# A change to a kernel

A Trainium2 kernel in Tile. Each change is traced through the code before it is run; then its result is given, and at the end why.

## The inputs

From the reference program:

~~~python
D_MODEL = 1024
BATCH = 1
SEQ = 1024
DEPTH = 2
DEC_BATCH = 1
DEC_SEQ = 32
PAST_LEN = 256
CHUNK = 64
N_A_LAYERS = DEPTH // 2
N_B_LAYERS = DEPTH - N_A_LAYERS
A_EXPAND = 128
A_HEADS = D_MODEL // A_EXPAND
A_DK = A_EXPAND
A_DV = D_MODEL // A_HEADS
B_HEAD_DIM = 64
B_Q_HEADS = D_MODEL // B_HEAD_DIM
B_KV_HEADS = 4
B_GROUP = B_Q_HEADS // B_KV_HEADS
WINDOW = 128
WIN_CHUNKS = WINDOW // CHUNK
D_FF = -(-8 * D_MODEL // (3 * 256)) * 256
ROPE_THETA = 10000.0
NORM_EPS = 1e-6
kernel_name = "hgrn2_yoco_swa_sink_stream_step"
F32 = jnp.float32
_drawn_inputs = setup_inputs
def setup_inputs(seed: int = 0) -> dict:
    key = jax.random.key(seed)
    ks = jax.random.split(key, 24)
    nrm = jax.random.normal
    D = D_MODEL
    QW = B_Q_HEADS * B_HEAD_DIM
    KVW = B_KV_HEADS * B_HEAD_DIM
    return {
        "x_prompt": nrm(ks[0], (BATCH, SEQ, D), F32),
        "x_sample": nrm(ks[1], (DEC_BATCH, DEC_SEQ, D), F32),
        "state_hgrn": 0.5 * nrm(ks[2], (N_A_LAYERS, DEC_BATCH, A_HEADS, A_DK, A_DV), F32),
        "cache_k": nrm(ks[3], (DEC_BATCH, WINDOW, B_KV_HEADS, B_HEAD_DIM), F32),
        "cache_v": nrm(ks[4], (DEC_BATCH, WINDOW, B_KV_HEADS, B_HEAD_DIM), F32),
        "norm_mix_pre": 1.0 + 0.05 * nrm(ks[5], (DEPTH, D), F32),
        "norm_mix_post": 1.0 + 0.05 * nrm(ks[6], (DEPTH, D), F32),
        "norm_ffn_pre": 1.0 + 0.05 * nrm(ks[7], (DEPTH, D), F32),
        "norm_ffn_post": 1.0 + 0.05 * nrm(ks[8], (DEPTH, D), F32),
        "w_ffn_in": nrm(ks[9], (DEPTH, D, 2 * D_FF), F32) * D ** -0.5,
        "w_ffn_out": nrm(ks[10], (DEPTH, D_FF, D), F32) * D_FF ** -0.5,
        "w_a_in": nrm(ks[11], (N_A_LAYERS, D, 4 * D), F32) * D ** -0.5,
        "a_lower_bound": 0.1 * nrm(ks[12], (DEPTH, D), F32),
        "a_out_norm": 1.0 + 0.05 * nrm(ks[13], (N_A_LAYERS, A_HEADS, A_DV), F32),
        "w_a_out": nrm(ks[14], (N_A_LAYERS, D, D), F32) * D ** -0.5,
        "kv_norm": 1.0 + 0.05 * nrm(ks[15], (D,), F32),
        "w_kv": nrm(ks[16], (D, 2 * KVW), F32) * D ** -0.5,
        "w_b_q": nrm(ks[17], (N_B_LAYERS, D, QW), F32) * D ** -0.5,
        "b_sinks": 0.5 * nrm(ks[18], (N_B_LAYERS, B_Q_HEADS), F32),
        "w_b_out": nrm(ks[19], (N_B_LAYERS, QW, D), F32) * QW ** -0.5,
    }
def setup_inputs(seed=0):
    import zlib
    import numpy as np
    out = dict(_drawn_inputs(seed))
    spreads = {}
    factors = {'b_sinks': 8.0}
    for name, (base, spread) in spreads.items():
        noise = np.random.default_rng([zlib.crc32(name.encode()), seed]).standard_normal(out[name].shape)
        drawn = base * np.exp(spread * noise) if base else spread * noise
        out[name] = __import__('jax').numpy.asarray(drawn.astype(out[name].dtype))
    for name, factor in factors.items():
        out[name] = (out[name] * factor).astype(out[name].dtype)
    return out
~~~

## The kernel

This version passes the check below. Parts that the changes do not touch are left out, as marked.

~~~python
import numpy as np
from contextlib import ExitStack, nullcontext
import concourse.bass as bass
import concourse.bacc as bacc
import concourse.tile as tile
from concourse import bass_utils, mybir
F32 = mybir.dt.float32
F32R = mybir.dt.float32r
BF16 = mybir.dt.bfloat16
I32 = mybir.dt.int32
U8 = mybir.dt.uint8
AF = mybir.ActivationFunctionType
ALU = mybir.AluOpType
AX = mybir.AxisListType
PSUM = bass.MemoryType.PSUM
D = 1024
KT = 8
NP = 1024
NS = 32
NT = NP + NS
BL = [(0, 384), (384, 384), (768, 288)]
NB = 3
EPS = 1e-6
NF = 22
FBLK = [2, 4, 4, 4, 4, 4]
NEG = -1.0e38
PV = {n: 8 * i for i, n in enumerate(
    ["mix_pre0", "mix_post0", "ffn_pre0", "ffn_post0", "mix_pre1", "mix_post1", "ffn_pre1", "ffn_post1",
     "kv", "a_out", "lb0", "lb1"])}
def _masks():
    s = np.arange(128)[:, None]
    m = np.zeros((128, 224), np.float32)
    def level(block, group, unit, off, cols):
        w = 0
        for G in range(block // group):
            for (b, delta) in cols:
                for i in range(unit):
                    ok = ((s % block) // group == G) & ((s % group) // unit == b - delta)
                    m[:, off + w] = ok[:, 0]
                    w += 1
        return off + w
# ... lines 42 to 47 left out
def build(nc, tc, I, O):
    ctx = ExitStack()
    mult, add, sub, mn = ALU.mult, ALU.add, ALU.subtract, ALU.min
    cp = ctx.enter_context(tc.tile_pool(name="cp", bufs=1))
    xp = ctx.enter_context(tc.tile_pool(name="xp", bufs=1))
    tp = ctx.enter_context(tc.tile_pool(name="tp", bufs=1))
    pm = ctx.enter_context(tc.tile_pool(name="pm", bufs=4, space=PSUM))
    wp = ctx.enter_context(tc.tile_pool(name="wp", bufs=1))
    def pool(name, side="left"):
        p = tc.tile_pool(name=name, bufs=1, reuse_waits="tile", side=side)
        return p, p.__enter__()
    def close(p):
        p.__exit__(None, None, None)
    def tt(tag, bufs):
        return tp.tile([128, 384], F32, tag=tag, name=tag, bufs=bufs)
    def mmps():
        return pm.tile([128, 512], F32, tag="mm", name="mm")
    def tmp(bufs=4):
        return tp.tile([128, 384], F32, tag="tmp", name="tmp", bufs=bufs)
    def wunit(src, scale=None, pieces=1):
        st = wp.tile([128, 1024], F32, tag="wst", name="wst", bufs=2)
# ... lines 69 to 71 left out
        wh = wp.tile([128, 1024], F32R, tag="wh", name="wh", bufs=4)
        wl = wp.tile([128, 1024], F32R, tag="wl", name="wl", bufs=4)
# ... lines 74 to 84 left out
    def wpair(arr, i, scale=None):
        return [wunit(arr[2 * i + k], None if scale is None else (scale, 4 * k)) for k in range(2)]
    first_units = [wunit(I["wfq"][0], pieces=2)]
    ident = cp.tile([128, 128], F32, name="ident")
    pv = cp.tile([128, 96], F32, name="pv")
    nc.sync.dma_start(pv, I["pv"])
    ones = cp.tile([128, 128], F32, name="ones")
    nc.vector.memset(ones, 1.0)
    def pcol(name, k):
        c = PV[name] + k
        return pv[:, c:c + 1]
    last_mm = [None]
    def mm_fm(ps, W, units, col, ah, al, nk=4, width=256, k_off=0):
        n = len(units) * nk * 3
        i = 0
        for u, (wh, wl) in enumerate(units):
            for k in range(nk):
                c = k * width + col
                h, l = wh[:, c:c + 128], wl[:, c:c + 128]
                a, b = ah(k_off + u * nk + k), al(k_off + u * nk + k)
                for (w, x) in ((h, a), (h, b), (l, a)):
                    last_mm[0] = nc.tensor.matmul(ps[:, :W], w, x, start=i == 0, stop=i == n - 1)
                    i += 1
    def mm_tm(ps, rows, units, xh, xl, t0):
        n = 24
        i = 0
        for u, (wh, wl) in enumerate(units):
            for k in range(4):
                h, l = wh[:, k * 256:k * 256 + 256], wl[:, k * 256:k * 256 + 256]
                kt = u * 4 + k
                a, b = xh[:, kt, t0:t0 + rows], xl[:, kt, t0:t0 + rows]
                for (x, w) in ((a, h), (b, h), (a, l)):
                    last_mm[0] = nc.tensor.matmul(ps[:rows, :256], x, w, start=i == 0, stop=i == n - 1)
                    i += 1
    def after_dense():
        return nullcontext() if last_mm[0] is None else tc.issue_after(last_mm[0].ins)
    def newton(dst, ss, n, cnt, wtag):
        v = tp.tile([128, n], F32, tag=wtag + "v", name="nv", bufs=2)
        t = tp.tile([128, n], F32, tag=wtag + "t", name="nt", bufs=2)
        nc.vector.tensor_scalar(v, ss, 1.0 / cnt, EPS, mult, add)
        nc.vector.tensor_scalar(dst.bitcast(I32), v.bitcast(I32), -0.5, float(0x5f3759df), mult, add)
        nc.vector.tensor_scalar(v, v, -0.5, None, mult)
        for _ in range(3):
            nc.vector.tensor_tensor(t, dst, dst, mult)
            nc.vector.tensor_tensor(t, t, v, mult)
            nc.vector.scalar_tensor_tensor(dst, t, 1.5, dst, add, mult)
    def newacc(b):
        acc = tt("acc", 3)
        if BL[b][1] < 384:
            nc.gpsimd.memset(acc[:, BL[b][1]:], 1.0)
        return acc
    def sq_acc(acc, W, src, first):
        if first:
            nc.scalar.activation(acc[:, :W], src, AF.Square)
        else:
            q = tmp()
            nc.scalar.activation(q[:, :W], src, AF.Square)
            nc.gpsimd.tensor_tensor(acc[:, :W], acc[:, :W], q[:, :W], add)
    def rstd(acc, r, ps=None):
        ps = mmps() if ps is None else ps
        with after_dense():
            for j in range(3):
                nc.tensor.matmul(ps[:, j:j + 1], acc[:, j * 128:(j + 1) * 128], ones[:, 0:1], start=True, stop=True)
        newton(r, ps[:, 0:3], 3, D, "n3")
    def rbcast(dst, r, W, ps=None):
        dm = tt("dm", 1).rearrange("p (a b) -> p a b", a=3)
        nc.vector.tensor_tensor(dm, ident.unsqueeze(1).broadcast_to([128, 3, 128]),
                                r.unsqueeze(2).broadcast_to([128, 3, 128]), mult)
        ps = mmps() if ps is None else ps
        with after_dense():
            nc.tensor.matmul(ps[:, :W], ones, dm.rearrange("p a b -> p (a b)")[:, :W], start=True, stop=True)
        nc.scalar.copy(dst[:, :W], ps[:, :W])
    def newx(b):
        W = BL[b][1]
        xh = xp.tile([128, KT, W], F32R, tag=f"xh{b}", name=f"xh{b}")
        xl = xp.tile([128, KT, W], F32R, tag=f"xl{b}", name=f"xl{b}")
        return xh, xl
    def put_x(b, k, src, xs, wname):
        W = BL[b][1]
        xh, xl = xs
        if wname is None:
            nc.scalar.copy(xh[:, k, :], src)
            nc.vector.tensor_tensor(xl[:, k, :], src, xh[:, k, :].bitcast(F32), sub)
        else:
            nc.scalar.activation(xh[:, k, :], src, AF.Copy, scale=pcol(wname, k))
            nc.vector.scalar_tensor_tensor(xl[:, k, :], src, pcol(wname, k), xh[:, k, :].bitcast(F32), mult, sub)
    def postnorm(b, mix, acc, w2, xold, wnext, spill, yout, done, more=None, fine=False):
        W = BL[b][1]
        xos = []
        def load():
            k = len(xos)
            if k < KT:
                xo = tt("xo", 2) if more is None or k % 5 < 2 else more()
                nc.sync.dma_start(xo[:, :W], xold[:, k, :])
                xos.append(xo)
        for _ in range(2 if more is None else 5):
            load()
        r2 = tp.tile([128, 3], F32, tag="r2", name="r2", bufs=2)
# ... lines 183 to 203 left out
        if yout is None:
            done(xs, None, None)
            yield
            r = cp.tile([128, 3], F32, tag=f"rt{b}", name=f"rt{b}")
            rstd(nacc, r)
            yield
            rb = cp.tile([128, W], F32, tag=f"rb{b}", name=f"rb{b}")
            rbcast(rb, r, W)
            done(xs, r, rb)
    def ffn(L, nx, post, wmix, w2, xold, wnext, spill, yout, res):
# ... lines 214 to 216 left out
        def fin_half(j, b, half):
            if j not in wu:
                wu[j] = wpair(I[f"wfi{L}"], j)
            if j not in gs:
                gs[j] = (gp.tile([128, NT], F32R, tag="gh", name="gh", bufs=5),
                         gp.tile([128, NT], F32R, tag="gl", name="gl", bufs=5))
            W = BL[b][1]
            xh, xl = nx[b][0]
            ps = mmps()
            mm_fm(ps, W, wu[j], 128 * half, lambda k: xh[:, k, :], lambda k: xl[:, k, :])
            return ps
        def fin_ev(j, b, pa, pb):
            c0, W = BL[b]
            rb = nx[b][2]
            gh, gl = gs[j]
            ta, tb = tmp(), tmp()
            nc.vector.tensor_tensor(ta[:, :W], pa[:, :W], rb[:, :W], mult)
            nc.scalar.activation(ta[:, :W], ta[:, :W], AF.Silu)
            nc.vector.tensor_tensor(tb[:, :W], pb[:, :W], rb[:, :W], mult)
            nc.vector.tensor_tensor(tb[:, :W], tb[:, :W], ta[:, :W], mult)
            nc.scalar.copy(gh[:, c0:c0 + W], tb[:, :W])
            nc.vector.tensor_tensor(gl[:, c0:c0 + W], tb[:, :W], gh[:, c0:c0 + W].bitcast(F32), sub)
        def fin(j, b):
            fin_ev(j, b, fin_half(j, b, 0), fin_half(j, b, 1))
# ... lines 241 to 250 left out
        for _ in post:
# ... lines 252 to 257 left out
        mix = mp.tile([128, KT, NT], F32, tag="mix", name="mix")
# ... lines 259 to 285 left out
        def step(b):
            if b not in ts:
                c0, W = BL[b]
                def done(*r):
                    res[b] = r
                ts[b] = postnorm(b, mix[:, :, c0:c0 + W], accs[b], w2, xold[b], wnext,
                                 None if spill is None else spill[b], None if yout is None else yout[b], done,
                                 lambda: mp.tile([128, 384], F32, tag="xo", name="xo", bufs=3))
            next(ts[b], None)
# ... lines 295 to 329 left out
    V, KE = nc.vector, nc.gpsimd
    xs, rts, rbs = [None] * NB, [None] * NB, [None] * NB
    lb = cp.tile([128, 8], F32, name="lb")
    oml = cp.tile([128, 8], F32, name="oml")
    l0, l1 = pv[:, PV["lb0"]:PV["lb0"] + 8], pv[:, PV["lb1"]:PV["lb1"] + 8]
    mx = cp.tile([128, 8], F32, name="mx")
    e0 = cp.tile([128, 8], F32, name="e0")
    e1 = cp.tile([128, 8], F32, name="e1")
# ... lines 338 to 350 left out
    def outproj(b, arr, pre, w2, xold, wnext, spill, fine=False):
        W = BL[b][1]
        oh, ol = os[b]
        mix = mbs[b].tile([128, KT, 384], F32, tag="mixb", name="mixb", bufs=1)
        acc = newacc(b)
        for k in range(KT):
            if k % 2 == 0:
                units = wpair(arr, k // 2, scale=pre)
            ps = mmps()
            mm_fm(ps, W, units, (k % 2) * 128, lambda q: oh[:, q, :], lambda q: ol[:, q, :])
            nc.scalar.copy(mix[:, k, :W], ps[:, :W])
            sq_acc(acc, W, mix[:, k, :W], k == 0)
            yield
        def done(*r):
            nx[b] = r
        yield from postnorm(b, mix[:, :, :W], acc, w2, xold[b], wnext, spill[b], None, done, fine=fine)
    def go(g, n=1):
        for _ in range(n):
            next(g, None)
    with tc.tile_pool(name="hp", bufs=1) as hp, \
            tc.tile_pool(name="hps", bufs=1, space=PSUM) as hps:
        def ht(tag, bufs=2):
            return hp.tile([128, 384], F32, tag=tag, name=tag, bufs=bufs)
        def xload(b, mid=None):
            W = BL[b][1]
            xs[b] = newx(b)
            acc = newacc(b)
            if b < 2:
                xa = mb.tile([128, KT, 384], F32, tag="mixb", name="mixb", bufs=1)
# ... lines 380 to 392 left out
            r = rts[b] = cp.tile([128, 3], F32, tag=f"rt{b}", name=f"rt{b}")
            rstd(acc, r, hps.tile([128, 512], F32, tag="po", name="po", bufs=1) if b == 0 else None)
            yield
            rb = rbs[b] = cp.tile([128, W], F32, tag=f"rb{b}", name=f"rb{b}")
            rbcast(rb, r, W, hps.tile([128, 512], F32, tag="hs", name="hs", bufs=1) if b == 0 else None)
# ... lines 398 to 400 left out
        msk = hp.tile([128, 224], U8, name="msk")
# ... lines 402 to 404 left out
        NAT = 2
        ats = [hp.tile([128, 3, 128], F32, name=f"at{i}") for i in range(NAT)]
        at32s = [hp.tile([128, 3, 32], F32, name=f"at32_{i}") for i in range(NAT)]
# ... lines 408 to 410 left out
        vts, o_raw, ssq, r_o = {}, {}, {}, {}
        state = [hp.tile([128, 128], F32, name=f"state{h}") for h in range(8)]
        def vproj(p, b):
            units = wpair(I["wi"], p)
            W = BL[b][1]
            vt = vts[p, b] = hp.tile([128, 3, 256], F32, tag="vt", name="vt", bufs=2)
            for jl in range(3):
                rows = min(128, W - jl * 128)
                ps = mmps()
                mm_tm(ps, rows, units, xs[b][0], xs[b][1], jl * 128)
                yield
                nc.scalar.activation(vt[:rows, jl, :], ps[:rows, :256], AF.Copy, scale=rts[b][:rows, jl:jl + 1])
        v0 = vproj(0, 0)
        def gproj(p, b):
            units = wpair(I["wg"], p)
            W = BL[b][1]
            ro = hp.tile([128, 6], F32, tag="ro", name="ro", bufs=2)
            newton(ro, ssq[p, b], 6, 128, "n6")
            for jl in range(3):
# ... lines 430 to 432 left out
                sg = hp.tile([128, 256], F32, tag="sg", name="sg", bufs=2)
# ... lines 434 to 440 left out
        def stage_a(c, h, b):
            W = BL[b][1]
# ... lines 443 to 448 left out
            c["XX"] = XX = hp.tile([128, 96, 10], F32, tag="XX", name="XX", bufs=2)
# ... lines 450 to 473 left out
        def stage_b(c):
# ... lines 475 to 477 left out
            c["YY"] = YY = hp.tile([128, 24, 28], F32, tag="YY", name="YY", bufs=1)
            c["ZZ"] = ZZ = hp.tile([128, 6, 112], F32, tag="ZZ", name="ZZ", bufs=1)
            c["K4"], c["K16"], c["K64"], c["Q64"] = K4, K16, K64, Q64 = ht("K4"), ht("K16", 1), ht("K64"), ht("Q64")
            SF = hp.tile([128, 96, 2], F32, tag="SF", name="SF", bufs=1)
            D4 = hp.tile([128, 96], F32, tag="D4", name="D4", bufs=1)
            D16 = hp.tile([128, 24], F32, tag="D16", name="D16", bufs=1)
            c["D64"] = D64 = hp.tile([128, 6], F32, tag="D64", name="D64", bufs=2)
            def suffix(Dv, n):
                KE.tensor_tensor(SF[:, :n, 1], Dv[:, :, 2], Dv[:, :, 3], mult)
                KE.tensor_tensor(SF[:, :n, 0], Dv[:, :, 1], SF[:, :n, 1], mult)
            Fv = Ft[:, :Wp].rearrange("p (g i) -> p g i", i=4)
            X = XX[:, :W4]
# ... lines 490 to 492 left out
            Y = YY[:, :W16]
# ... lines 494 to 527 left out
            Z = ZZ[:, :G]
# ... lines 529 to 535 left out
        def masked(at, at32, pa, pb, rows, q0, n):
            qs = slice(q0, q0 + n)
            def mask(off, g, x, x0, x1):
                m = msk[:rows, off:off + g * x].rearrange("p (g x) -> p g x", x=x)[:, :, x0:x1]
                return m.unsqueeze(1).broadcast_to([rows, n, g, x1 - x0])
# ... lines 541 to 548 left out
            for j in range(0, rows, 32):
                nc.scalar.copy(at[j:j + 32, qs, j:j + 32], at32[j:j + 32, qs])
            if rows == 32:
                V.copy_predicated(at[:32, q0, 16:32], msk[:32, 128:144], pb[:32, q0, 0:16])
                return
            for h0 in (0, 64):
                hs = slice(h0, h0 + 64)
                for (o0, x0, x1) in ((16, 0, 48), (32, 48, 80), (48, 80, 96)):
                    V.copy_predicated(at[hs, qs, h0 + o0:h0 + 64],
                                      msk[hs, 128 + x0:128 + x1].unsqueeze(1).broadcast_to([64, n, x1 - x0]),
                                      pb[hs, qs, x0:x1])
            nc.scalar.copy(at[0:64, qs, 64:128], pb[0:64, qs, 96:160])
        def stage_c(c):
            b = c["b"]
            Kt, XX, YY, ZZ, K4, K16, K64, Q64 = (c[n] for n in ("K", "XX", "YY", "ZZ", "K4", "K16", "K64", "Q64"))
            c["n"] = n = 3 if b < 2 else 2
            c["AT"] = at = ats[at_i[0] % NAT]
            at32 = at32s[at_i[0] % NAT]
            at_i[0] += 1
            pa = hps.tile([128, 512], F32, tag="hsc", name="psA", bufs=2)[:, :384].rearrange("p (q x) -> p q x", q=3)
            pb = hps.tile([128, 512], F32, tag="hsc", name="psB", bufs=2)[:, :480].rearrange("p (q x) -> p q x", q=3)
            blocks = [(q, j) for q in range(n) for j in range(4)] + ([(2, 0)] if b == 2 else [])
            for (q, j) in blocks:
                rs = slice(32 * j, 32 * j + 32)
                cs = slice(q * 128 + 32 * j, q * 128 + 32 * j + 32)
                g = 32 * q + 8 * j
                nc.tensor.matmul(pa[rs, q, 0:80], Kt[:, cs], XX[:, g:g + 8, :].rearrange("p a b -> p (a b)"),
                                 start=True, stop=True, skip_group_check=True)
            for (q, j) in blocks:
                rs = slice(32 * j, 32 * j + 32)
                cs = slice(q * 128 + 32 * j, q * 128 + 32 * j + 32)
                g = 8 * q + 2 * j
                nc.tensor.matmul(pa[rs, q, 80:128].rearrange("p (a b) -> p a b", a=2), K4[:, cs], YY[:, g:g + 2, 4:28],
                                 start=True, stop=True, skip_group_check=True)
            if b == 2:
                nc.tensor.matmul(pb[:32, 2, 0:16], K16[:, 256:288], ZZ[:, 4, 16:32], start=True, stop=True,
                                 skip_group_check=True)
            for q in range(n):
                for h in range(2):
                    hs = slice(64 * h, 64 * h + 64)
                    nc.tensor.matmul(pb[hs, q, 0:96], K16[:, q * 128 + 64 * h:q * 128 + 64 * h + 64],
                                     ZZ[:, 2 * q + h, 16:112], start=True, stop=True, skip_group_check=True)
            for q in range(n):
                nc.tensor.matmul(pb[0:64, q, 96:160], K64[:, q * 128:q * 128 + 64],
                                 Q64[:, q * 128 + 64:q * 128 + 128], start=True, stop=True, skip_group_check=True)
            masked(at, at32, pa, pb, 128, 0, n)
            if b == 2:
                masked(at, at32, pa, pb, 32, 2, 1)
            c["D128"] = D128 = hp.tile([128, 3], F32, tag="D128", name="D128", bufs=2)
            Qh = Q64[:, :n * 128].rearrange("p (c t i) -> p c t i", t=2, i=64)
            Kh = K64[:, :n * 128].rearrange("p (c t i) -> p c t i", t=2, i=64)
            Dh = c["D64"][:, :2 * n].rearrange("p (c t) -> p c t", t=2)
            V.tensor_tensor(Qh[:, :, 1], Qh[:, :, 1], Dh[:, :, 0:1].broadcast_to([128, n, 64]), mult)
            KE.tensor_tensor(Kh[:, :, 0], Kh[:, :, 0], Dh[:, :, 1:2].broadcast_to([128, n, 64]), mult)
            KE.tensor_tensor(D128[:, :n], Dh[:, :, 0], Dh[:, :, 1], mult)
        def stage_d(c):
            h, b, n = c["h"], c["b"], c["n"]
            hc = (h % 2) * 128
            vt = vts[h // 2, b]
            Q64, K64 = c["Q64"], c["K64"]
            oraw = o_raw[h, b] = hp.tile([128, 3, 128], F32, tag="oraw", name="oraw", bufs=9)
            if h % 2 == 0:
                ssq[h // 2, b] = hp.tile([128, 6], F32, tag="ssq", name="ssq", bufs=2)
# ... lines 612 to 615 left out
            if b == 2:
                chunks.append((2, 32, c["AT"][:, 2, :], c["D64"][:, 4:5]))
                S0 = hp.tile([128, 128], F32, tag="S", name="S", bufs=1)
                nc.sync.dma_start(S0, I["state"][h])
            pt = hps.tile([128, 512], F32, tag="hs", name="pt", bufs=1)
            kT = hp.tile([128, 3, 128], F32, tag="kT", name="kT", bufs=1)
            po = hps.tile([128, 512], F32, tag="po", name="po", bufs=1)
            for (q, rows, _, _) in chunks:
                nc.tensor.transpose(pt[:rows, q * 128:q * 128 + 128], K64[:, q * 128:q * 128 + rows], ident)
            kTf = kT.rearrange("p a b -> p (a b)")
            nc.scalar.copy(kTf[:, :n * 128], pt[:, :n * 128])
            if b == 2:
                nc.scalar.copy(kTf[:32, 256:384], pt[:32, 256:384])
            for (q, rows, at, _) in chunks:
                nc.tensor.matmul(po[:rows, q * 128:q * 128 + 128], at[:rows, :rows], vt[:rows, q, hc:hc + 128],
                                 start=q == 0, stop=False, skip_group_check=True)
            yield
            pu = hps.tile([128, 512], F32, tag="hs", name="pu", bufs=1)
            for (q, rows, _, _) in chunks:
                nc.tensor.matmul(pu[:, q * 128:q * 128 + 128], kT[:rows, q], vt[:rows, q, hc:hc + 128],
                                 start=True, stop=True)
            for (q, rows, _, dcol) in chunks:
                j = 3 * b + q
                S = S0 if j == 8 else state[h]
                pq = pu[:, q * 128:q * 128 + 128]
                if j == 0:
                    nc.scalar.copy(S, pq)
                    continue
                nc.tensor.matmul(po[:rows, q * 128:q * 128 + 128], Q64[:, q * 128:q * 128 + rows], S, start=False,
                                 stop=True, skip_group_check=True)
                V.scalar_tensor_tensor(S, S, dcol, pq, mult, add)
                if j == 7:
                    nc.sync.dma_start(O["st_p"][h], S)
                if j == 8:
                    nc.sync.dma_start(O["st_s"][h], S)
                if q < 2:
                    yield
            of = oraw.rearrange("p a b -> p (a b)")
            nc.scalar.copy(of[:, :n * 128], po[:, :n * 128])
            if b == 2:
                nc.scalar.copy(of[:32, 256:384], po[:32, 256:384])
            for (q, rows, _, _) in chunks:
                jk = hp.tile([128, 128], F32, tag="jk", name="jk", bufs=1)
                nc.scalar.activation(jk[:rows], oraw[:rows, q, :], AF.Square, accum_out=sso[:rows, q:q + 1])
        def oback(b):
            W = BL[b][1]
            oh, ol = os[b] = newx(b)
            for h in range(8):
                pt = hps.tile([128, 512], F32, tag="hsc", name="pgt", bufs=2)
                for jl in range(3):
                    rows = min(128, W - jl * 128)
                    nc.tensor.transpose(pt[:, jl * 128:jl * 128 + rows], o_raw[h, b][:rows, jl, :],
                                        ident[:rows, :rows])
                nc.scalar.copy(oh[:, h, :], pt[:, :W])
                V.tensor_tensor(ol[:, h, :], pt[:, :W], oh[:, h, :].bitcast(F32), sub)
        def op0(b):
            return outproj(b, I["wao"], "a_out", "mix_post0", xin, "ffn_pre0", xs0d)
        OP = [op0(b) for b in range(NB)]
        p1 = p2 = None
        xld = None
        for b in range(NB):
            fill = {h: [] for h in range(8)}
            for p in range(4):
                fill[2 * p].append(lambda p=p, b=b: go(v0 if p == b == 0 else vproj(p, b), 4))
                if p < 3:
                    fill[2 * p + 3].append(lambda p=p, b=b: gproj(p, b))
            if b > 0:
                fill[1].append(lambda b=b: (gproj(3, b - 1), oback(b - 1)))
                o = OP[b - 1]
                for h in (2, 3, 4):
                    fill[h].append(lambda o=o: go(o, 2))
                if b == 1:
                    fill[6].append(lambda o=o: go(o, 2))
            if b == 2:
                for h, n in ((0, 1), (1, 2), (4, 1), (5, 1)):
                    fill[h].insert(0, lambda n=n: go(OP[0], n))
            for h in range(8):
                c = {}
                ga = stage_a(c, h, b)
                gd = stage_d(p2) if p2 is not None else iter(())
                go(ga)
                go(gd)
                go(ga)
                go(gd, 2)
                if p1 is not None:
                    stage_c(p1)
                go(gd, 2)
# ... lines 703 to 705 left out
                p2, p1 = p1, c
                if xld is not None:
                    go(xld)
                if b + 1 < NB and h == 3:
                    xld = xload(b + 1)
                    go(xld)
# ... lines 712 to 723 left out
    for i in range(8):
        go(post)
        if i in (0, 1, 5, 7):
            go(OP[1], 2 if i == 1 else 1)
    def run(g):
        for _ in g or ():
            pass
    res = [None] * NB
    f0 = ffn(0, nx, post, (mb2c, mbc), "ffn_post0", xs0d, None, xs1d, None, res)
    next(f0)
    apc, ap = pool("ap")
    kbs, kds, vts, cosin = [None] * NB, [None] * NB, [None] * 9, [None] * NB
    xs, rts, rbs = [None] * NB, [None] * NB, [None] * NB
    def take(b):
        xs[b], rts[b], rbs[b] = res[b]
    def split_v(vf, rows, vt):
        vv = vf[:rows].rearrange("p (g d) -> p g d", g=4)
        nc.scalar.copy(vt[:rows, :, 0:64], vv)
        nc.vector.tensor_tensor(vt[:rows, :, 64:128], vv, vt[:rows, :, 0:64].bitcast(F32), sub)
        return vt
    def rope(b, units, res):
        W = BL[b][1]
        xh, xl = xs[b]
        pA = mmps()
        mm_fm(pA, W, units, 0, lambda k: xh[:, k, :], lambda k: xl[:, k, :])
        yield
        pB = mmps()
        mm_fm(pB, W, units, 128, lambda k: xh[:, k, :], lambda k: xl[:, k, :])
        if cosin[b] is None:
            yield
            c0 = BL[b][0]
            cosin[b] = [ap.tile([128, 384], F32, tag=t, name=t, bufs=1) for t in ("cosr", "sinr")]
            for t, n in zip(cosin[b], ("cos", "sin")):
                nc.sync.dma_start(t[:, :W], I[n][:, c0:c0 + W])
                nc.gpsimd.tensor_tensor(t[:, :W], t[:, :W], rbs[b][:, :W], mult)
        cosr, sinr = cosin[b]
        a = ap.tile([128, 2, 384], F32, tag="ra", name="ra", bufs=1)
        t1, t2 = tmp(), tmp()
        nc.vector.tensor_tensor(a[:, 0, :W], pA[:, :W], cosr[:, :W], mult)
        nc.vector.tensor_tensor(t2[:, :W], pA[:, :W], sinr[:, :W], mult)
        nc.vector.tensor_tensor(t1[:, :W], pB[:, :W], sinr[:, :W], mult)
        nc.vector.tensor_tensor(a[:, 1, :W], pB[:, :W], cosr[:, :W], mult)
        nc.gpsimd.tensor_tensor(a[:, 0, :W], a[:, 0, :W], t1[:, :W], sub)
        nc.gpsimd.tensor_tensor(a[:, 1, :W], a[:, 1, :W], t2[:, :W], add)
        res.append(a)
    def kproj(b):
        c0, W = BL[b]
        r = []
        yield from rope(b, wpair(I["wk"], 0, scale="kv"), r)
        a = r[0]
        kd = kds[b] = tc.dram_tile([4, 2, 32, W], F32, name=f"kd{b}")
        for hf in range(2):
            nc.sync.dma_start(kd[:, hf], a[:, hf, :W])
        kb = kbs[b] = ap.tile([128, 4, 512], F32, tag="kb", name="kb", bufs=2)
        for du in range(2):
            rs = slice(du * 64, du * 64 + 64)
            if b > 0:
                nc.sync.dma_start(kb[rs, :, 0:128], kds[b - 1].rearrange("g hf r t -> (hf r) g t")[:, :, 256:384])
            nc.sync.dma_start(kb[rs, :, 128:128 + W], kd.rearrange("g hf r t -> (hf r) g t"))
        if b == 2:
            nc.sync.dma_start(O["kp"], a[:, :, 128:256])
            nc.sync.dma_start(O["ks"][:, :, 96:128], a[:, :, 256:288])
    def vproj1(b):
        W = BL[b][1]
        xh, xl = xs[b]
        units = wpair(I["wv"], 0, scale="kv")
        for jl in range(3):
            rows = min(128, W - jl * 128)
            ps = mmps()
            mm_tm(ps, rows, units, xh, xl, jl * 128)
            yield
            vf = tmp()[:, :256]
            nc.scalar.activation(vf[:rows], ps[:rows, :256], AF.Copy, scale=rts[b][:rows, jl:jl + 1])
            j = 3 * b + jl
            if j == 7:
                nc.sync.dma_start(O["vp"], vf)
            if j == 8:
                nc.sync.dma_start(O["vs"][96:128, :], vf[:32])
            vts[j] = split_v(vf, rows, ap.tile([128, 4, 128], F32R, tag="vt", name="vt", bufs=6))
            if jl < 2:
                yield
    take(0)
# ... lines 806 to 811 left out
    go(gv)
    ap2c, ap2 = pool("ap2")
    mbc, mb = pool("mb1", "right")
    mbs[:] = [mb, mb, None]
    os = [None] * NB
    nx = [None] * NB
    with tc.tile_pool(name="aps", bufs=1, space=PSUM, reuse_waits="tile") as aps:
        nsink = ap2.tile([128, 16], F32, name="nsink")
        nc.sync.dma_start(nsink, I["sinks"])
        nc.vector.tensor_scalar(nsink, nsink, -1.0, None, mult)
        mkf = tmp()
        nc.sync.dma_start(mkf, I["mk"])
        mk = ap2.tile([128, 384], BF16, name="mk")
        nc.vector.tensor_copy(mk, mkf)
        kc = ap2.tile([128, 4, 128], F32, name="kc")
        nc.sync.dma_start(kc, I["ckd"])
        vcf = tmp()[:, :256]
        nc.sync.dma_start(vcf, I["cv"])
        vc = split_v(vcf, 128, ap2.tile([128, 4, 128], F32R, name="vc"))
        nc.sync.dma_start(O["ks"][:, :, 0:96], I["ckf"][:, :, 32:128])
        nc.sync.dma_start(O["vs"][0:96, :], I["cv"][32:128, :])
        qts = {}
        def qproj(b, g):
            W = BL[b][1]
            r = []
            yield from rope(b, wpair(I["wq"], g, scale="mix_pre1"), r)
            a = r[0]
            qd = tc.dram_tile([2, 2, 2, 32, W], F32, name=f"qd{b}_{g}")
            for hf in range(2):
                nc.sync.dma_start(qd[:, :, hf].rearrange("pi pr r t -> (pi pr) r t"), a[:, hf, :W])
            qt = ap2.tile([128, 2, W], F32, tag="qt", name="qt", bufs=4)
            nc.sync.dma_start(qt, qd.rearrange("pi pr hf r t -> (pr hf r) pi t"))
            qts[b, g] = qt
        def att_s(b, g, jl):
            j = 3 * b + jl
            samp = j == 8
            rows = 32 if samp else 128
            qs = slice(jl * 128, jl * 128 + rows)
            kb = kbs[b]
            if samp:
                keys = [(kc, 0, 128), (kb, 384, 32)]
                vals = [(vc, 128), (vts[8], 32)]
                lo, kend = 0, 160
            elif j == 0:
                keys, vals, lo, kend = [(kb, 128, 128)], [(vts[0], 128)], 128, 256
            else:
                keys, vals, lo, kend = [(kb, jl * 128, 256)], [(vts[j - 1], 128), (vts[j], 128)], 0, 256
            rm = ap2.tile([128, 4], F32, tag="rm", name="rm", bufs=2)
            pss = []
            for pr in range(2):
                ps = aps.tile([128, 512], F32, tag="sc", name="sc", bufs=2)
                pvw = ps.rearrange("p (h k) -> p h k", h=2)
                rsl = slice(pr * 64, pr * 64 + 64)
                for pi in range(2):
                    lhs = qts[b, g][rsl, pi, qs]
                    off = lo
                    for (kt_, k0, n) in keys:
                        nc.tensor.matmul(pvw[:rows, pi, off:off + n], lhs, kt_[rsl, g, k0:k0 + n],
                                         start=pi == 0 and off == lo, stop=samp, skip_group_check=True)
                        off += n
                if not samp:
                    if lo == 0:
                        nc.tensor.matmul(pvw[:, :, 0:64], mk[rsl, 0:128], mk[rsl, 128:256], start=False,
                                         stop=True, skip_group_check=True)
                    nc.tensor.matmul(pvw[:, :, 192:256], mk[rsl, 0:128], mk[rsl, 256:384], start=False,
                                     stop=True, skip_group_check=True)
                nc.vector.tensor_reduce(rm[:rows, pr:4:2], pvw[:rows, :, lo:kend], AX.X, ALU.max)
                pss.append(pvw)
            ng = ap2.tile([128, 4], F32, tag="ng", name="ng", bufs=2)
            es = ap2.tile([128, 4], F32, tag="es", name="es", bufs=2)
            rs = ap2.tile([128, 4], F32, tag="rs", name="rs", bufs=2)
            nsg = nsink[:rows, 4 * g:4 * g + 4]
            nc.vector.scalar_tensor_tensor(ng[:rows], rm[:rows], -0.125, nsg, mult, mn)
            nc.vector.tensor_tensor(es[:rows], ng[:rows], nsg, sub)
            P = ap2.tile([128, 4, 256], F32, tag="P", name="P", bufs=2)
            for hh in (0, 2, 1, 3):
                nc.scalar.activation(P[:rows, hh, lo:kend], pss[hh % 2][:rows, hh // 2, lo:kend], AF.Exp,
                                     bias=ng[:rows, hh:hh + 1], scale=0.125, accum_out=rs[:rows, hh:hh + 1])
            nc.scalar.activation(es[:rows], es[:rows], AF.Exp)
            nc.vector.tensor_tensor(rs[:rows], rs[:rows], es[:rows], add)
            nc.vector.reciprocal(rs[:rows], rs[:rows])
            for hh in range(4):
                nc.vector.tensor_scalar(P[:rows, hh, lo:kend], P[:rows, hh, lo:kend], rs[:rows, hh:hh + 1], None, mult)
            return dict(b=b, g=g, rows=rows, qs=qs, vals=vals, lo=lo, P=P)
        def att_t(c):
            rows, P = c["rows"], c["P"]
            N = 4 * rows
            off = c["lo"]
            c["pt"] = []
            for (vt, n) in c["vals"]:
                ptp = aps.tile([128, 512], F32, tag="pt", name="ptp", bufs=2)
                for hh in range(4):
                    nc.tensor.transpose(ptp[:n, hh * rows:hh * rows + rows], P[:rows, hh, off:off + n],
                                        ident[:rows, :rows])
                off += n
                pth = ap2.tile([128, 512], F32R, tag="pth", name="pth", bufs=2)
                ptl = ap2.tile([128, 512], F32R, tag="ptl", name="ptl", bufs=2)
                nc.scalar.copy(pth[:n, :N], ptp[:n, :N])
                nc.vector.tensor_tensor(ptl[:n, :N], ptp[:n, :N], pth[:n, :N].bitcast(F32), sub)
                c["pt"].append((pth, ptl))
        def att_v(c):
            rows, g, qs, vals = c["rows"], c["g"], c["qs"], c["vals"]
            N = 4 * rows
            oh, ol = os[c["b"]]
            pav = aps.tile([128, 512], F32, tag="pt", name="pav", bufs=2)
            for i, ((vt, n), (pth, ptl)) in enumerate(zip(vals, c["pt"])):
                nc.tensor.matmul(pav[:, :N], vt[:n, g, :], pth[:n, :N], start=i == 0, stop=False)
                nc.tensor.matmul(pav[:, :N], vt[:n, g, :], ptl[:n, :N], start=False, stop=i == len(vals) - 1)
            pw = pav[:, :N].rearrange("p (pi pr q) -> p pi pr q", pi=2, pr=2)
            ot = tmp()[:, :256].rearrange("p (a q) -> p a q", a=2)
            nc.scalar.copy(ot[0:64, :, :rows], pw[64:128, :, 0, :])
            nc.scalar.copy(ot[64:128, :, :rows], pw[0:64, :, 1, :])
            nc.vector.tensor_tensor(ot[0:64, :, :rows], ot[0:64, :, :rows], pw[0:64, :, 0, :], add)
            nc.vector.tensor_tensor(ot[64:128, :, :rows], ot[64:128, :, :rows], pw[64:128, :, 1, :], add)
            nc.scalar.copy(oh[:, 2 * g:2 * g + 2, qs], ot[:, :, :rows])
            nc.vector.tensor_tensor(ol[:, 2 * g:2 * g + 2, qs], ot[:, :, :rows],
                                    oh[:, 2 * g:2 * g + 2, qs].bitcast(F32), sub)
        def op1(b):
            return outproj(b, I["wbo"], None, "mix_post1", xs1d, "ffn_pre1", xs2d, b == 0)
        go(gv, 4)
        gq = [qproj(0, g) for g in range(4)]
# ... lines 933 to 942 left out
        OP = [op1(b) for b in range(NB)]
# ... lines 944 to 952 left out
        plan[2] = {0: [(p, 1)], 1: [(p, 1)], 2: [(p, 1)], 3: [(p, 1), (q[3], 1)], 4: [(p, 2), (q[3], 1)],
                   5: [(p, 3), (o, 1)], 6: [(o, 1)], 7: [(o, 1), (p, 1)], 8: [(o, 1)], 9: [(o, 1), (p, 1)],
                   10: [(o, 1)], 11: [(o, 1)], 12: [(o, 1)]}
        for b in range(NB):
            os[b] = newx(b)
            prev = None
            for u in range(13):
                c = att_s(b, u // 3, u % 3) if u < 12 else None
                for f, n in plan[b][u]:
                    go(f, n)
                if prev is not None:
                    att_t(prev)
                if prev is not None:
                    att_v(prev)
                prev = c
        close(ap2c)
    mb2c, mbs[2] = pool("mb1b", "right")
    post = OP[2]
    for i in range(8):
        go(post)
        if i in (1, 2, 6, 7):
            go(OP[1], 2 if i == 2 else 1)
    close(apc)
    run(ffn(1, nx, post, (mb2c, mbc), "ffn_post1", xs2d, None, None, [O[f"y{b}"] for b in range(NB)], [None] * NB))
    ctx.close()
def _units(w, groups):
    k, _ = w.shape
    out = []
    for cols in groups:
        sub = w[:, cols].reshape(k // 512, 4, 128, 256)
        out.append(sub.transpose(0, 2, 1, 3).reshape(k // 512, 128, 1024))
    return np.ascontiguousarray(np.concatenate(out, 0))
def _fout_units(w):
    out = []
    k = 0
    for f in FBLK:
        width = 1024 // f
        blk = w[k * 128:(k + f) * 128].reshape(f, 128, f, width)
        out.append(blk.transpose(2, 1, 0, 3).reshape(f, 128, 1024))
        k += f
    return np.ascontiguousarray(np.concatenate(out, 0))
def pack(inp):
    g = {k: np.asarray(v) for k, v in inp.items()}
    x = np.concatenate([g["x_prompt"][0], g["x_sample"][0]], 0)
    xt = x.T.reshape(KT, 128, NT).transpose(1, 0, 2)
    A = {f"x{b}": np.ascontiguousarray(xt[:, :, c0:c0 + W]) for b, (c0, W) in enumerate(BL)}
# ... lines 999 to 1019 left out
    A["pv"] = np.ascontiguousarray(np.concatenate([v.reshape(8, 128).T for v in vecs], 1))
    A["sinks"] = np.ascontiguousarray(np.broadcast_to(g["b_sinks"][0][None, :], (128, 16)))
    A["state"] = np.ascontiguousarray(g["state_hgrn"][0, 0])
    ck = g["cache_k"][0].reshape(128, 4, 2, 32)
    ckd = ck.transpose(2, 3, 1, 0).reshape(64, 4, 128)
    A["ckd"] = np.ascontiguousarray(np.concatenate([ckd, ckd], 0))
    A["ckf"] = np.ascontiguousarray(ck.transpose(1, 3, 2, 0).reshape(128, 2, 128))
    A["cv"] = np.ascontiguousarray(g["cache_v"][0].reshape(128, 256))
    A["ident"] = np.eye(128, dtype=np.float32)
    A["msk"] = _masks()
    mk = np.zeros((128, 384), np.float32)
    for r0 in (0, 64):
        mk[r0, 64:128] = 1.0
        mk[r0 + 1, 0:64] = 1.0
        mk[r0, 128:256] = NEG
        mk[r0 + 1, 256:384] = NEG
    A["mk"] = mk
    pos = np.concatenate([np.arange(NP), 256 + np.arange(NS)]).astype(np.float32)
    inv = (np.float64(10000.0) ** (-(np.arange(32).astype(np.float32) / np.float32(32)).astype(np.float64))).astype(
        np.float32)
    ang = (pos[None, :] * inv[:, None]).astype(np.float32).astype(np.float64)
    A["cos"] = np.ascontiguousarray(np.tile(np.cos(ang).astype(np.float32), (4, 1)))
    A["sin"] = np.ascontiguousarray(np.tile(np.sin(ang).astype(np.float32), (4, 1)))
    return A
OUTS = {**{f"y{b}": (128, KT, W) for b, (_, W) in enumerate(BL)},
        "st_p": (8, 128, 128), "st_s": (8, 128, 128), "kp": (128, 2, 128), "ks": (128, 2, 128),
        "vp": (128, 256), "vs": (128, 256)}
def unpack(R):
    y = np.concatenate([R[f"y{b}"] for b in range(NB)], 2).transpose(1, 0, 2).reshape(D, NT).T
    def kk(a):
        return np.ascontiguousarray(a.reshape(4, 32, 2, 128).transpose(3, 0, 2, 1).reshape(1, 128, 4, 64))
    return (np.ascontiguousarray(y[:NP])[None], np.ascontiguousarray(y[NP:])[None],
            R["st_p"][None, None], R["st_s"][None, None],
            kk(R["kp"]), R["vp"].reshape(1, 128, 4, 64), kk(R["ks"]), R["vs"].reshape(1, 128, 4, 64))
def kernel(**inputs):
    A = pack(inputs)
    nc = bacc.Bacc("TRN2", target_bir_lowering=False, num_devices=1)
    I = {k: nc.dram_tensor("in_" + k, v.shape, mybir.dt.from_np(v.dtype), kind="ExternalInput").ap()
         for k, v in A.items()}
    O = {k: nc.dram_tensor("out_" + k, s, F32, kind="ExternalOutput").ap() for k, s in OUTS.items()}
    with tile.TileContext(nc) as tc:
        build(nc, tc, I, O)
    r = bass_utils.run_bass_kernel_spmd(nc, [{"in_" + k: v for k, v in A.items()}], core_ids=[0])
    return unpack({k: r.results[0]["out_" + k] for k in OUTS})
~~~

## The check

Each version is built for the chip and then run in the instruction-level simulator with its race detector on. The run must end, and the outputs must be finite and agree with the reference within bounds. A version can fail by a data race, a semaphore race, a deadlock, NaN or inf, wrong values, a read of memory that it has not written, or a refusal by the build. The simulator fills memory that was never written with NaN and refuses most reads of bytes that still belong to an earlier tile. Tile gives a tile its slot at its first write; tiles of one tag take their slots in the order in which the code first writes them, while other ready work may be reordered; a deadlock over slots is found when the kernel is built.

## Change 1, to the kernel above

~~~diff
--- before.py
+++ after.py
@@ -736,11 +736,6 @@
     xs, rts, rbs = [None] * NB, [None] * NB, [None] * NB
     def take(b):
         xs[b], rts[b], rbs[b] = res[b]
-    def split_v(vf, rows, vt):
-        vv = vf[:rows].rearrange("p (g d) -> p g d", g=4)
-        nc.scalar.copy(vt[:rows, :, 0:64], vv)
-        nc.vector.tensor_tensor(vt[:rows, :, 64:128], vv, vt[:rows, :, 0:64].bitcast(F32), sub)
-        return vt
     def rope(b, units, res):
         W = BL[b][1]
         xh, xl = xs[b]
@@ -792,14 +787,13 @@
             ps = mmps()
             mm_tm(ps, rows, units, xh, xl, jl * 128)
             yield
-            vf = tmp()[:, :256]
+            j = 3 * b + jl
+            vf = vts[j] = ap.tile([128, 256], F32, tag="vt", name="vt", bufs=6)
             nc.scalar.activation(vf[:rows], ps[:rows, :256], AF.Copy, scale=rts[b][:rows, jl:jl + 1])
-            j = 3 * b + jl
             if j == 7:
                 nc.sync.dma_start(O["vp"], vf)
             if j == 8:
                 nc.sync.dma_start(O["vs"][96:128, :], vf[:32])
-            vts[j] = split_v(vf, rows, ap.tile([128, 4, 128], F32R, tag="vt", name="vt", bufs=6))
             if jl < 2:
                 yield
     take(0)
@@ -825,9 +819,8 @@
         nc.vector.tensor_copy(mk, mkf)
         kc = ap2.tile([128, 4, 128], F32, name="kc")
         nc.sync.dma_start(kc, I["ckd"])
-        vcf = tmp()[:, :256]
-        nc.sync.dma_start(vcf, I["cv"])
-        vc = split_v(vcf, 128, ap2.tile([128, 4, 128], F32R, name="vc"))
+        vc = ap2.tile([128, 256], F32, name="vc")
+        nc.sync.dma_start(vc, I["cv"])
         nc.sync.dma_start(O["ks"][:, :, 0:96], I["ckf"][:, :, 32:128])
         nc.sync.dma_start(O["vs"][0:96, :], I["cv"][32:128, :])
         qts = {}
@@ -857,75 +850,78 @@
             else:
                 keys, vals, lo, kend = [(kb, jl * 128, 256)], [(vts[j - 1], 128), (vts[j], 128)], 0, 256
             rm = ap2.tile([128, 4], F32, tag="rm", name="rm", bufs=2)
-            pss = []
+            pss = [aps.tile([128, 512], F32, tag="sc", name="sc", bufs=2).rearrange("p (h k) -> p h k", h=2)
+                   for _ in range(2)]
+            for pi in range(2):
+                off = lo
+                for (kt_, k0, n) in keys:
+                    for pr in range(2):
+                        rsl = slice(pr * 64, pr * 64 + 64)
+                        nc.tensor.matmul(pss[pr][:rows, pi, off:off + n], qts[b, g][rsl, pi, qs],
+                                         kt_[rsl, g, k0:k0 + n], start=pi == 0 and off == lo, stop=samp,
+                                         skip_group_check=True)
+                    off += n
+            if not samp:
+                for (c0, k0) in ((0, 128), (192, 256)):
+                    if c0 < lo:
+                        continue
+                    for pr in range(2):
+                        rsl = slice(pr * 64, pr * 64 + 64)
+                        nc.tensor.matmul(pss[pr][:, :, c0:c0 + 64], mk[rsl, 0:128], mk[rsl, k0:k0 + 128], start=False,
+                                         stop=True, skip_group_check=True)
             for pr in range(2):
-                ps = aps.tile([128, 512], F32, tag="sc", name="sc", bufs=2)
-                pvw = ps.rearrange("p (h k) -> p h k", h=2)
-                rsl = slice(pr * 64, pr * 64 + 64)
-                for pi in range(2):
-                    lhs = qts[b, g][rsl, pi, qs]
-                    off = lo
-                    for (kt_, k0, n) in keys:
-                        nc.tensor.matmul(pvw[:rows, pi, off:off + n], lhs, kt_[rsl, g, k0:k0 + n],
-                                         start=pi == 0 and off == lo, stop=samp, skip_group_check=True)
-                        off += n
-                if not samp:
-                    if lo == 0:
-                        nc.tensor.matmul(pvw[:, :, 0:64], mk[rsl, 0:128], mk[rsl, 128:256], start=False,
-                                         stop=True, skip_group_check=True)
-                    nc.tensor.matmul(pvw[:, :, 192:256], mk[rsl, 0:128], mk[rsl, 256:384], start=False,
-                                     stop=True, skip_group_check=True)
-                nc.vector.tensor_reduce(rm[:rows, pr:4:2], pvw[:rows, :, lo:kend], AX.X, ALU.max)
-                pss.append(pvw)
+                nc.vector.tensor_reduce(rm[:rows, pr:4:2], pss[pr][:rows, :, lo:kend], AX.X, ALU.max)
             ng = ap2.tile([128, 4], F32, tag="ng", name="ng", bufs=2)
             es = ap2.tile([128, 4], F32, tag="es", name="es", bufs=2)
-            rs = ap2.tile([128, 4], F32, tag="rs", name="rs", bufs=2)
+            rs = ap2.tile([128, 4], F32, tag="rs", name="rs", bufs=3)
             nsg = nsink[:rows, 4 * g:4 * g + 4]
             nc.vector.scalar_tensor_tensor(ng[:rows], rm[:rows], -0.125, nsg, mult, mn)
             nc.vector.tensor_tensor(es[:rows], ng[:rows], nsg, sub)
-            P = ap2.tile([128, 4, 256], F32, tag="P", name="P", bufs=2)
+            P = ap2.tile([128, 4, 256], F32, tag="P", name="P", bufs=3)
             for hh in (0, 2, 1, 3):
                 nc.scalar.activation(P[:rows, hh, lo:kend], pss[hh % 2][:rows, hh // 2, lo:kend], AF.Exp,
                                      bias=ng[:rows, hh:hh + 1], scale=0.125, accum_out=rs[:rows, hh:hh + 1])
             nc.scalar.activation(es[:rows], es[:rows], AF.Exp)
             nc.vector.tensor_tensor(rs[:rows], rs[:rows], es[:rows], add)
             nc.vector.reciprocal(rs[:rows], rs[:rows])
-            for hh in range(4):
-                nc.vector.tensor_scalar(P[:rows, hh, lo:kend], P[:rows, hh, lo:kend], rs[:rows, hh:hh + 1], None, mult)
-            return dict(b=b, g=g, rows=rows, qs=qs, vals=vals, lo=lo, P=P)
+            return dict(b=b, g=g, rows=rows, qs=qs, vals=vals, lo=lo, P=P, rs=rs)
         def att_t(c):
             rows, P = c["rows"], c["P"]
             N = 4 * rows
             off = c["lo"]
             c["pt"] = []
-            for (vt, n) in c["vals"]:
+            for i, (vt, n) in enumerate(c["vals"]):
                 ptp = aps.tile([128, 512], F32, tag="pt", name="ptp", bufs=2)
                 for hh in range(4):
                     nc.tensor.transpose(ptp[:n, hh * rows:hh * rows + rows], P[:rows, hh, off:off + n],
                                         ident[:rows, :rows])
                 off += n
-                pth = ap2.tile([128, 512], F32R, tag="pth", name="pth", bufs=2)
-                ptl = ap2.tile([128, 512], F32R, tag="ptl", name="ptl", bufs=2)
-                nc.scalar.copy(pth[:n, :N], ptp[:n, :N])
-                nc.vector.tensor_tensor(ptl[:n, :N], ptp[:n, :N], pth[:n, :N].bitcast(F32), sub)
-                c["pt"].append((pth, ptl))
+                pts = ap2.tile([128, 512], F32, tag="pts", name="pts", bufs=4)
+                if i == 0:
+                    nc.scalar.copy(pts[:n, :N], ptp[:n, :N])
+                else:
+                    nc.vector.tensor_copy(pts[:n, :N], ptp[:n, :N])
+                c["pt"].append(pts)
         def att_v(c):
-            rows, g, qs, vals = c["rows"], c["g"], c["qs"], c["vals"]
-            N = 4 * rows
+            rows, g, vals = c["rows"], c["g"], c["vals"]
+            po = c["po"] = mmps()
+            for hh in range(4):
+                for i, ((vt, n), pts) in enumerate(zip(vals, c["pt"])):
+                    nc.tensor.matmul(po[:rows, hh * 64:hh * 64 + 64], pts[:n, hh * rows:hh * rows + rows],
+                                     vt[:n, g * 64:g * 64 + 64], start=i == 0, stop=i == len(vals) - 1)
+            ot = c["ot"] = ap2.tile([128, 256], F32, tag="ot", name="ot", bufs=2)
+            nc.vector.tensor_tensor(ot[:rows].rearrange("p (h d) -> p h d", h=4),
+                                    po[:rows, 0:256].rearrange("p (h d) -> p h d", h=4),
+                                    c["rs"][:rows].unsqueeze(2).broadcast_to([rows, 4, 64]), mult)
+        def att_o(c):
+            rows, g, qs, po, ot = c["rows"], c["g"], c["qs"], c["po"], c["ot"]
             oh, ol = os[c["b"]]
-            pav = aps.tile([128, 512], F32, tag="pt", name="pav", bufs=2)
-            for i, ((vt, n), (pth, ptl)) in enumerate(zip(vals, c["pt"])):
-                nc.tensor.matmul(pav[:, :N], vt[:n, g, :], pth[:n, :N], start=i == 0, stop=False)
-                nc.tensor.matmul(pav[:, :N], vt[:n, g, :], ptl[:n, :N], start=False, stop=i == len(vals) - 1)
-            pw = pav[:, :N].rearrange("p (pi pr q) -> p pi pr q", pi=2, pr=2)
-            ot = tmp()[:, :256].rearrange("p (a q) -> p a q", a=2)
-            nc.scalar.copy(ot[0:64, :, :rows], pw[64:128, :, 0, :])
-            nc.scalar.copy(ot[64:128, :, :rows], pw[0:64, :, 1, :])
-            nc.vector.tensor_tensor(ot[0:64, :, :rows], ot[0:64, :, :rows], pw[0:64, :, 0, :], add)
-            nc.vector.tensor_tensor(ot[64:128, :, :rows], ot[64:128, :, :rows], pw[64:128, :, 1, :], add)
-            nc.scalar.copy(oh[:, 2 * g:2 * g + 2, qs], ot[:, :, :rows])
-            nc.vector.tensor_tensor(ol[:, 2 * g:2 * g + 2, qs], ot[:, :, :rows],
-                                    oh[:, 2 * g:2 * g + 2, qs].bitcast(F32), sub)
+            for a in range(2):
+                nc.tensor.transpose(po[:, 256 + a * rows:256 + a * rows + rows], ot[:rows, a * 128:a * 128 + 128],
+                                    ident[:rows, :rows])
+            pw = po[:, 256:256 + 2 * rows].rearrange("p (a q) -> p a q", a=2)
+            nc.scalar.copy(oh[:, 2 * g:2 * g + 2, qs], pw)
+            nc.vector.tensor_tensor(ol[:, 2 * g:2 * g + 2, qs], pw, oh[:, 2 * g:2 * g + 2, qs].bitcast(F32), sub)
         def op1(b):
             return outproj(b, I["wbo"], None, "mix_post1", xs1d, "ffn_pre1", xs2d, b == 0)
         go(gv, 4)
@@ -953,6 +949,7 @@
         plan[2] = {0: [(p, 1)], 1: [(p, 1)], 2: [(p, 1)], 3: [(p, 1), (q[3], 1)], 4: [(p, 2), (q[3], 1)],
                    5: [(p, 3), (o, 1)], 6: [(o, 1)], 7: [(o, 1), (p, 1)], 8: [(o, 1)], 9: [(o, 1), (p, 1)],
                    10: [(o, 1)], 11: [(o, 1)], 12: [(o, 1)]}
+        last_o = []
         for b in range(NB):
             os[b] = newx(b)
             prev = None
@@ -960,11 +957,14 @@
                 c = att_s(b, u // 3, u % 3) if u < 12 else None
                 for f, n in plan[b][u]:
                     go(f, n)
+                if last_o:
+                    att_o(last_o.pop())
                 if prev is not None:
                     att_t(prev)
-                if prev is not None:
                     att_v(prev)
+                    last_o.append(prev)
                 prev = c
+            att_o(last_o.pop())
         close(ap2c)
     mb2c, mbs[2] = pool("mb1b", "right")
     post = OP[2]
~~~

### Trace

1. Hunks in order.
   - `split_v` is removed.
   - `vproj1` writes `vts[j]` as a [128, 256] F32 tile, tag `vt`, 6 slots.
   - `vc` becomes [128, 256] F32, filled by DMA.
   - `att_s` takes both `sc` tiles first and interleaves the `pr` matmuls. `rs` and `P` go to 3 slots, and the scaling of `P` is dropped.
   - `att_t` evacuates into one F32 tile `pts`, 4 slots.
   - `att_v` computes [rows, 64] blocks into an `mm` bank and scales into `ot`, 2 slots. New `att_o` transposes `ot` into columns 256 onward of that bank and fills `oh`, `ol`.
   - The loop gains `last_o`.

2. V bytes. `nc.scalar.activation(vf[:rows], ps[:rows, :256], ...)` writes `vts[j]`. For j=7 rows=128, so the DMA to `O["vp"]` reads a full tile. For j=8, W=288 gives rows=32; the DMA reads `vf[:32]`, and `vals` uses `(vts[8], 32)`. Does the cached V keep its layout? `split_v` viewed 256 columns as (g d), and `vt[:n, g * 64:g * 64 + 64]` picks the same columns. No unwritten row is read.

3. Score accumulation flags. Non-sample, j=1: lo=0, keys n=256. For pi=0, each bank gets one matmul with start, columns 0 to 255 of half 0. For pi=1, start is false on the other half, where the bits were cleared, so it overwrites. Masks then add at columns 0:64 and 192:256 of both halves, where the bits are set.
   - j=0: lo=128, one key of 128. Start at pi=0; `c0 < lo` skips c0=0; 192 is kept. The old code did the mask under `lo == 0` likewise.
   - j=8: lo=0, keys 128 then 32. The second has off=128, so no start, on clear bits; no mask, stop=samp.
   Does one `pr` clear the other's bits? `pss[0]` and `pss[1]` are separate tiles and so separate banks, and each start clears only its own.

4. Row tiles. The two `pr` streams use operand partitions 0-63 and 64-127 and now alternate. The Trainium skill's page on PSUM says different row tiles into one bank collide. Here `pss[pr]` binds row tile to bank one to one, including the `mk[rsl, ...]` matmuls, so no bank sees both.

5. `sc` slots. Two tiles, two slots. Unit u+1's first writes wait for the exps of unit u, which need only unit u's scores and `ng`. Nothing in unit u waits for unit u+1, so no cycle.

6. Head order. `hh = 2*pi + pr`: `rm[:rows, pr:4:2]` and `pss[hh % 2][..., hh // 2, ...]` agree. `ptp` puts head hh at `hh * rows`. Output block hh in `po` is columns hh*64 to hh*64+63. `ot` columns a*128 to a*128+127 hold heads 2a and 2a+1. Transposed, partition p is pr*64+d with a=pi. The old `ot` had pr=0 in partitions 0-63 and pr=1 in 64-127, with axis a=pi. Same placement.

7. Scaling. Each row q has one `rs` per head, and out rows are q partitions, so `c["rs"][:rows].unsqueeze(2).broadcast_to([rows, 4, 64])` divides each head once. `P` unscaled is at most 1, since `ng` is the min of the negated scaled max and negated sink. `rs` already contains the sink term before the reciprocal. No range problem.

8. The `po` bank. Each hh group has start at i=0 and stop at the last. Does the start of hh=1 damage hh=0? It clears bits, not data, and hh=0 is complete. For rows=128, the transposes fill 256:384 and 384:512, exactly 512 columns. For rows=32 they fill 256:288 and 288:320, and `pw` reads 256:320. The transposes depend on `ot`, whose instruction reads `po` columns 0:256, so that read precedes them. Scalar and Vector reads of `pw` in one bank are dependencies within one tile, ordered as two engines on the same bank.

9. Operand legality. `pts` and `vt` are both F32; lhsT [n, rows], rhs [n, 64], output [rows, 64]. `ot` multiply has one PSUM input, one SBUF. The `ol` subtraction has `pw` in PSUM and `oh` in SBUF, one PSUM input. The copy into `pts` is Scalar or Vector, never GpSimd. Tail n=32: `pts[:32, :128]` is written and exactly that is read.

10. Tile lifetimes by hand. u=0: `att_s(0)`, fillers. u=1: `att_s(1)`, fillers, `last_o` empty, then `att_t`, `att_v` of 0, push. u=2: `att_s(2)`, fillers, `att_o(0)`, then 1. u=12: no new unit, fillers, `att_o(10)`, `att_t`/`att_v(11)`, push; then the trailing `att_o(11)`. Two `P` and two `rs` are live against three slots. One `ot` is live against two. `pts` needs two per unit against four. The final `att_o` comes before `close(ap2c)`.

11. Does any consumer read `os[b]` too early? Unit 11's `oh` used to be written at u=12 after the fillers, and still is later than every filler of block b. Any filler reading all eight slices of `os[b]` must run in a later block, and `att_o` is finished by then.

12. `mm` slots. `po` is now held from `att_v` across the next unit's fillers, out of 4. `rope` can hold `pA` and `pB` over a yield, `vproj1` holds `ps`. Could a fifth first write be stuck? Part of the plan (lines 944 to 952) is left out. In printed `plan[2]`, q[3] steps at u=3 and u=4. Even with four held, `po` needs only the `ot` multiply, two transposes into an already slotted bank and evacuations to `oh`/`ol`; none needs a new `mm` tile, and ready work may pass the waiting one. `pA`'s readers similarly need no other `mm` slot beyond `pB`. A cycle is not shown.

13. `vt` slots. `ps` now waits on the `vt` slot directly, rather than through a `tmp`. j=6 reuses the slot of `vts[0]`, last read in block 0. j=8 reuses `vts[2]`, last read by block 1's jl=0 units. Those `att_v` calls also need an `mm` slot; one blocked `ps` leaves three. No cycle follows from printed lines.

14. Space. `ap`: six `vt` slots shrink by 1024 bytes each, -6144. `ap2`: `vc` -1024, third `P` +4096, `ot` +2048, `pth`/`ptl` 8192 replaced by `pts` 8192, and a small `rs` slot. Net about -1 KiB with both pools open. PSUM: 4 + 2 + 2 = 8 banks, unchanged.

15. Weighing. Layout, flags, normalisation and lifetimes all close. The riskiest new access is the `mm` bank held over fillers and written again by `att_o`; it closes with `att_o(last_o.pop())` placed before the next `att_v`, whose work needs no new `mm` slot. The remaining doubt is slot pressure in the left-out plan. The forecast is a pass.

Verdict before the run: it passes the check (chance of passing: 86 in 100).

### Result

The version deadlocked.

~~~text
DeadlockException: Deadlock detected!
Tile xo_19622 (needed by I-19623, InstDMACopy from kernel.py::178) is waiting for a slot of tag 'xo' (without tag= or offset=, a tile's tag is its name) of pool 'tp' (bufs=2); all of that tag's slots are held by xo_19484, xo_19486.
Tile xh2_19225 (needed by I-19431, InstTensorCopy from kernel.py::923) is waiting for a slot of tag 'xh2' (without tag= or offset=, a tile's tag is its name) of pool 'xp' (bufs=1); all of that tag's slots are held by xh2_16224.
Tile wst_20163 (needed by I-20164, InstDMACopy from kernel.py::71) is waiting for a slot of tag 'wst' (without tag= or offset=, a tile's tag is its name) of pool 'wp' (bufs=2); all of that tag's slots are held by wst_19964, wst_19970.
Tile wh_19966 (needed by I-19968, InstTensorCopy from kernel.py::82) is waiting for a slot of tag 'wh' (without tag= or offset=, a tile's tag is its name) of pool 'wp' (bufs=4); all of that tag's slots are held by wh_19509, wh_19521, wh_19788, wh_19794.
Tile mm_19614 (needed by I-19615, InstMatmult from kernel.py::155) is waiting for a slot of tag 'mm' (without tag= or offset=, a tile's tag is its name) of pool 'pm' (bufs=4); all of that tag's slots are held by mm_19363, mm_19447, mm_19531, mm_19574.
Tile pts_19918 (needed by I-19919, InstTensorCopy from kernel.py::901) is waiting for a slot of tag 'pts' (without tag= or offset=, a tile's tag is its name) of pool 'ap2' (bufs=4); all of that tag's slots are held by pts_19685, pts_19692, pts_19834, pts_19841.
Tile sc_19939 (needed by I-19941, InstMatmult from kernel.py::860) is waiting for a slot of tag 'sc' (without tag= or offset=, a tile's tag is its name) of pool 'aps' (bufs=2); all of that tag's slots are held by sc_19855, sc_19856.
Tile rs_19869 (needed by I-19873, InstActivation from kernel.py::882) is waiting for a slot of tag 'rs' (without tag= or offset=, a tile's tag is its name) of pool 'ap2' (bufs=3); all of that tag's slots are held by rs_19473, rs_19600, rs_19720.
[cut]
~~~

## Trying a fix

The message is cut after `rs`. Line 923 is the `oh` copy in `att_o`; its block 2 tile `xh2_19225` waits for `xh2_16224`, the input activations, whose last readers are likely the two `q[3]` steps at u=3 and u=4. Units 0, 1 and 2 call `att_v` at u=1, 2 and 3, and each `po` keeps its `mm` bank until that copy. With likely `pA` from u=3, that fills the four slots. At u=4 the `rbcast` matmul, line 155, needs `mm_19614`; `pB` queues behind it, so the last `xh2_16224` reads never come. The old `att_v` left its PSUM tile for `ot`, a `tmp`, before touching `oh`; the change's `po = c["po"] = mmps()` set this off. The `q[3]` matmuls must precede the first `po`; moving them needs no extra buffer.

~~~diff
--- before.py
+++ after.py
@@ -947,5 +947,5 @@
                    12: [(o, 1)]}
         p, o = OP[0], OP[1]
-        plan[2] = {0: [(p, 1)], 1: [(p, 1)], 2: [(p, 1)], 3: [(p, 1), (q[3], 1)], 4: [(p, 2), (q[3], 1)],
+        plan[2] = {0: [(p, 1), (q[3], 1)], 1: [(p, 1), (q[3], 1)], 2: [(p, 1)], 3: [(p, 1)], 4: [(p, 2)],
                    5: [(p, 3), (o, 1)], 6: [(o, 1)], 7: [(o, 1), (p, 1)], 8: [(o, 1)], 9: [(o, 1), (p, 1)],
                    10: [(o, 1)], 11: [(o, 1)], 12: [(o, 1)]}
~~~

At u=0 and u=1 the fillers run before block 2's first `att_v`, so `pA` and `pB` get banks and release the old `xh2` before any `po` waits for it. `qt` should replace block 1's last query tile, read before block 2. Two weight pairs still fit the four `wh` slots, and no space is added. The risk is the left-out definition of `q` and plans 0 and 1, though the holders shown belong to block 2. Chance of passing: 80 in 100.

The patched version passed the check.

The run confirms that moving both `q[3]` steps to u=0 and u=1 removes the deadlock; the patched version was not run on a chip. This cures the fault and keeps the whole change, giving up only the later placing of those steps. That they read `xs[2]` and that line 155 belongs to u=4 were guesses at left-out lines. The printed part of the message also does not show what kept `pA` from being freed; its two readers do not read `pB`. "must precede the first `po`" is too strong: freeing `po` before the `oh` copy, as the old `att_v` freed `pav`, should also serve.

## Why change 1 failed

The deciding rule comes from the code and the message: an `mm` slot stays taken until its tile's last reader has run. In `att_o` those readers write `oh` and `ol`, from `os[b] = newx(b)`, whose tags have one slot each, shared with `xs[b]`.

On a chip. The build stops while the instructions are being ordered, so no program exists and nothing reaches a chip.

The trace in hindsight. Step 12 went wrong: "`po` needs only the `ot` multiply, two transposes into an already slotted bank and evacuations to `oh`/`ol`; none needs a new `mm` tile". It assumed that the destinations of the evacuations had slots. The same step named `pB` as the only further `mm` slot needed after `pA`, but did not ask whether `pB` could get one. Its "ready work may pass the waiting one" does not help `pB`, since tiles of one tag are first written in the order of the code. Step 11 asked only who reads `os[b]` too early, never whether `newx(b)` could get its slot.

The printed lines were enough to raise the doubt, though the definition of `q` is left out: tag `xh{b}` in a pool with `bufs=1`, `(q[3], 1)` at u=3 and u=4 of `plan[2]`, and `pB` reading `xs[b]`. Step 15 repeated the error by closing on `att_o(last_o.pop())`. Step 5 has the same gap: it says that the exps "need only unit u's scores and `ng`", but they also need slots for `P` and `rs`, and the message shows the exp on line 882 waiting for an `rs` slot. That wait follows from the full `mm` tag, because the last reader of `rs` is the `ot` multiply, which needs `po`.

To carry over. When a change keeps a tile, in PSUM or in SBUF, until a write into another tile, check whether that destination's slot is still held, and by which later instructions. Then count the slots held at the point where those instructions, or work that they wait for, need a slot of the kept tile's tag.
